# A change to a kernel

A Trainium2 kernel in raw Bass. Each change is traced through the code before it is run; then its result is given, and at the end why.

## The inputs

From the reference program:

~~~python
D_MODEL = 1024
BATCH = 1
SEQ = 512
DEPTH = 1
PLE_DIM = 256
D_FF = 2816
N_HEADS = 8
N_KV_HEADS = 2
HEAD_DIM = 64
HEADS_PER_GROUP = N_HEADS // N_KV_HEADS
NSA_WIDTH = N_HEADS * HEAD_DIM
KV_WIDTH = N_KV_HEADS * HEAD_DIM
S5_WIDTH = D_MODEL - NSA_WIDTH
S5_GROUP = 16
S5_GROUPS = S5_WIDTH // S5_GROUP
S5_STATE = 64
CMP_LEN = 32
CMP_STRIDE = 16
CMP_HIDDEN = 256
SEL_BLOCK = 64
SEL_TOPK = 16
WINDOW = 512
Q_BLOCK = 128
ROPE_THETA = 10000.0
RMS_EPS = 1e-6
NEG = -1e30
BIG = 1e9
IN_COLS = NSA_WIDTH + 6 * KV_WIDTH + 3 * N_HEADS + S5_WIDTH
DEPTH_2 = 2
D_RG = D_MODEL
RG_HEADS = 8
RG_HEAD_DIM = D_RG // RG_HEADS
D_ML = D_MODEL
ML_HEADS = 4
ML_HEAD_DIM = D_ML // ML_HEADS
D_MIX = D_RG + D_ML
D_IN = 2 * D_RG + 3 * D_ML
CONV_WIDTH = 4
RG_C = 8.0
ML_CHUNK = 128
EPS = 1e-6
_drawn_inputs = setup_inputs
def setup_inputs(seed=0):
    out = dict(first_inputs(seed))
    for name, value in second_inputs(seed + 1).items():
        if name != "x":
            out[name + "_2"] = value
    return out
def setup_inputs(seed=0):
    import zlib
    import numpy as np
    out = dict(_drawn_inputs(seed))
    spreads = {}
    factors = {'norm_ffn1': 2.755,
     'norm_mix': 3.773,
     'cmp_pe_k': 8.0,
     'cmp_pe_v': 3.057,
     's5_a_re': 64.0,
     's5_a_im': 2.874,
     's5_log_dt': 2.899,
     's5_b_re': 4.05,
     's5_b_im': 4.067,
     's5_c_re': 4.102,
     's5_c_im': 4.021,
     's5_b_glu': 8.0,
     'norm_ffn2': 3.112,
     'norm_ple': 6.803,
     'norm_g_2': 8.0,
     'rg_conv_b_2': 5.302,
     'rg_w_a_2': 2.871,
     'rg_b_a_2': 23.766,
     'rg_b_x_2': 8.0,
     'ml_conv_b_2': 8.0,
     'ml_w_if_2': 8.0,
     'ml_norm_g_2': 8.0,
     'final_g_2': 8.15}
    for name, (base, spread) in spreads.items():
        noise = np.random.default_rng([zlib.crc32(name.encode()), seed]).standard_normal(out[name].shape)
        drawn = base * np.exp(spread * noise) if base else spread * noise
        out[name] = jnp.asarray(drawn.astype(out[name].dtype))
    for name, factor in factors.items():
        out[name] = (out[name] * factor).astype(out[name].dtype)
    return out
~~~

## The kernel

This version passes the check below. Parts that the changes do not touch are left out, as marked.

~~~python
import itertools
from contextlib import ExitStack
import numpy as np
import concourse.bass as bass
from concourse import mybir
ALU = mybir.AluOpType
ACT = mybir.ActivationFunctionType
F32 = mybir.dt.float32
F32R = mybir.dt.float32r
AXX = mybir.AxisListType.X
P = 128
T = 512
KD = 8
NEG = -1e30
EPS = 1e-6
# ... lines 16 to 73 left out
    spots, at = [], 0
    for k, n in enumerate(sizes):
        at = 0 if at + n > space else at
        spots.append((at, tuple(j for j in range(max(0, k - 12), k) if spots[j][0] < at + n and at < spots[j][0] + sizes[j])))
# ... lines 78 to 82 left out
    def up(self, *name):
        self.n += self.step
        self.value[name] = self.n
        return self.sem, self.step
    def at(self, *name):
        if not name:
            return self.sem, max(self.value.values(), default=self.step)
        if self.dry:
            return self.sem, self.value.get(name, self.step)
        return self.sem, self.value[name]
    def name(self, *name):
        self.value[name] = self.n
# ... lines 95 to 97 left out
    def then_inc(self, sem, n):
        return self
# ... lines 100 to 102 left out
    def wait_ge(self, sem, value):
        if value > self.seen.get(sem.name, 0):
            self.seen[sem.name] = value
            if self.e is not None:
                self.e.wait_ge(sem, value)
# ... lines 108 to 125 left out
        self.reciprocal = e.reciprocal if e else _nothing
# ... lines 127 to 142 left out
M_, A_, S_ = ALU.mult, ALU.add, ALU.subtract
# ... lines 144 to 249 left out
def program(nc, D, out):
    ctx = ExitStack()
    with ctx:
        def sem(name):
            return ctx.enter_context(nc.semaphore(name))
        at = [0]
# ... lines 256 to 263 left out
        H = tiles_(sb("H", KD * T))
        at_tmp = at[0]
        TMP = tiles_(sb("TMP", 4 * T))
        SQ = tiles_(sb("SQ", 2 * T))
        ACC = sb("ACC", T)[:, :]
        TMPH = tiles_(place("TMPH", at_tmp, 7 * T, F32R))
        NRM = tiles_(place("NRM", at_tmp, 7 * T))
        RSf = sb("RS", 2 * T)
        RS, RR = RSf[:, 0:T], RSf[:, T:2 * T]
        CONST = sb("CONST", NCONST)
        VEC = sb("VEC", NVEC)
        MOD = sb("MOD", 48)
        GS = sb("GS", 40)
        TOK = sb("TOK", 8)[:, :]
# ... lines 278 to 290 left out
        YRH, YRL = tiles_(place("YRH", at_ar, 8 * T, F32R)), tiles_(place("YRL", at_ar + 8224, 8 * T, F32R))
# ... lines 292 to 301 left out
        def vec(name, i=None, n=1):
            a, w = VEC_AT[name]
            return VEC[:, a:a + w] if i is None else VEC[:, a + i:a + i + n]
        COS, SIN, IDENT, ONES, ROT = (const(n) for n in ("cos", "sin", "ident", "ones", "rot"))
# ... lines 306 to 318 left out
        P_, A, V, G = Sig(sem("s_pe_done")), Sig(sem("s_act_done")), Sig(sem("s_dve_done")), Sig(sem("s_pool_done"))
        HI, LO = Sig(sem("s_weights_hi")), Sig(sem("s_weights_lo"))
        raw_sem = [sem(f"s_raw_landed{i}") for i in range(NLAND)]
        ada_sem = [sem(f"s_ada_slot{i}") for i in range(2)]
        s_out = sem("s_out")
# ... lines 324 to 342 left out
        def split_order():
# ... lines 344 to 346 left out
            for used in range(1, len(order) + 1):
                ready = []
                while nxt < len(splits):
                    k = place_of[splits[nxt]][0]
                    over = [k - NLAND, *raw_spot[k][1], *(place_of[splits[o]][0] for o in half_spot[nxt][1])]
                    if max(over) >= used:
                        break
# ... lines 354 to 362 left out
        def hi_of(name, i):
            k, o, n = place_of[name, i]
            return WHI[:, half_spot[o][0]:half_spot[o][0] + n]
        def lo_of(name, i):
            k, o, n = place_of[name, i]
            return WLO[:, half_spot[o][0]:half_spot[o][0] + n]
        def rows(v, b):
            return v.rearrange("p (a b) -> p a b", b=b)
        bank_of = {}
        ring = []
        def take(pe, *name):
            b, sig, by = ring.pop(0)
            if sig is not None:
                pe.wait_ge(*sig.at(*by))
            bank_of[name] = b
            return PS[b], b
        def give(b, sig, *by):
            ring.append((b, sig, by))
        def bank(*name):
            return PS[bank_of.get(name, 0)]
# ... lines 383 to 394 left out
        TW1, TW2 = AR[:, 8448:9472], SQ[:, :, :].rearrange("p a t -> p (a t)")
# ... lines 396 to 398 left out
        HT = T // 2
# ... lines 400 to 433 left out
        S5T = [SQ[:, 0, :], SQ[:, 1, :], RR, ACC]
# ... lines 435 to 466 left out
        OG = [TMP[:, 0, :], TMP[:, 1, :], SQ[:, 0, :], SQ[:, 1, :], RS, RR, TMP[:, 2, :], TMP[:, 3, :]]
        GB = XR[:, 0, :]
        FE, FC, EE, MM, NM, ZR = (XR[:, i, :] for i in range(1, 7))
        LNF = XR[:, 7, :]
        WB = [XR[:, 0, :], XR[:, 1, :]]
        SUM = [XR[:, 3, :], ACC]
        SBF = [XR[:, 6, :], XR[:, 7, :], XR[:, 6, :]]
        def weighed(h, j):
            return SUM[h % 2] if j == 0 else SBF[j - 1]
# ... lines 476 to 481 stand in the diff
            for h in range(4):
                if h:
                    yield "open", h
                for j in range(3):
                    yield "score", h, j
                if h == 0:
                    yield "open", h
                else:
                    yield "finish", h - 1
# ... lines 491 to 499 left out
            yield "finish", 3
            yield "gated", 2
        def pe_program(e):
            pe = PE(e)
            ring[:] = [(b, None, ()) for b in range(7)]
            def mm(o, l, r, start, stop):
                return pe.matmul(o, l, r, start=start, stop=stop, skip_group_check=True)
            def dense3(o, name, i, xh, xl, ready, off=0, start=True, stop=True):
                n = place_of[name, i][2] // P
                hi, lo = rows(hi_of(name, i), P), rows(lo_of(name, i), P)
                for ks in (range(n - 1), (n - 1,)):
                    for k in ks:
                        pe.wait_ge(*HI.at(name, i))
                        pe.wait_ge(*ready(off + k)[0])
                        mm(o, hi[:, k, :], xh[off + k], start and k == 0, False)
                        pe.wait_ge(*LO.at(name, i))
                        mm(o, lo[:, k, :], xh[off + k], False, False)
                    for k in ks:
                        pe.wait_ge(*ready(off + k)[1])
                        t = mm(o, hi[:, k, :], xl[off + k], False, stop and k == n - 1)
# ... lines 520 to 526 left out
            def colsum(st):
                pe.wait_ge(*G.at("sq", st, 7))
# ... lines 529 to 531 left out
                mm(STAT[:, :], ONES, ACC, True, True).then_inc(*P_.up("colsum", st))
            def s5_weights():
                for z, src in enumerate((ATr, ATi)):
                    ps, b = take(pe, "s5_a", z)
                    pe.wait_ge(*V.at("s5_at"))
                    for y4 in range(4):
                        t = pe.transpose(ps[:, P * y4:P * y4 + P], src[:, 4 * y4:4 * y4 + 4, :].rearrange("p a b -> p (a b)"), IDENT)
# ... lines 539 to 548 left out
            def ffn(z):
# ... lines 550 to 565 left out
                P_.name("end", z)
# ... lines 567 to 573 left out
            def w_out(m, ks, first, last):
                hi, lo = rows(hi_of("w_out", m), P), rows(lo_of("w_out", m), P)
                o = w_out_banks[m][0][:, :]
                for k in ks:
                    pe.wait_ge(*HI.at("w_out", m))
                    pe.wait_ge(*A.at("part", k))
                    mm(o, hi[:, k, :], OH[:, k, :], first and k == ks[0], False)
                    pe.wait_ge(*LO.at("w_out", m))
                    mm(o, lo[:, k, :], OH[:, k, :], False, False)
                for k in ks:
                    pe.wait_ge(*V.at("part", k))
                    t = mm(o, hi[:, k, :], OL[:, k, :], False, last and k == ks[-1])
                if last:
                    t.then_inc(*P_.up("w_out", m))
            hc_banks, v_banks, out_bank = {}, {}, {}
            for step, *at_ in mix_order():
                if step == "u":
                    give(w_in(at_[0]), V, "u", at_[0])
                elif step == "rt":
                    ps, b = take(pe, "rt")
                    pe.wait_ge(*V.at("rs", "mix"))
                    for j in range(4):
                        t = pe.transpose(ps[:, P * j:P * j + P], RS[:, P * j:P * j + P], IDENT)
# ... lines 597 to 695 left out
                elif step == "v":
# ... lines 697 to 700 left out
                    hi, lo = rows(hi_of("w_inV", z), 280), rows(lo_of("w_inV", z), 280)
# ... lines 702 to 823 left out
            for m in range(KD):
                if m in (0, 3):
                    c = m // 3
                    hi, lo = rows(hi_of("w_ple", c), T), rows(lo_of("w_ple", c), T)
# ... lines 828 to 846 left out
            def square_sum(name, early, last, early_done, last_done):
                ps, b = take(pe, "square_sum", name)
                pe.wait_ge(*early_done)
                for j in range(4):
                    mm(ps[:, j:j + 1], early[:, P * j:P * j + P], ONES[:, 0:1], j == 0, False)
                pe.wait_ge(*last_done)
                for j in range(4):
                    t = mm(ps[:, j:j + 1], last[:, P * j:P * j + P], ONES[:, 0:1], False, True)
                t.then_inc(*P_.up("square_sum", name))
                give(b, V, "ms", name)
            def spread(name, at_):
                ps, b = take(pe, "spread", name)
                pe.wait_ge(*V.at("rstd", name))
                for j in range(4):
                    t = mm(ps[:, P * j:P * j + P], TOK[:, at_ + j:at_ + j + 1].to_broadcast([P, P]), IDENT, True, True)
                t.then_inc(*P_.up("spread", name))
                return b
# ... lines 864 to 891 left out
            pe.wait_ge(*A.at("sq", "l0", 7))
            for j in range(4):
                t = mm(ps[:, 2 * j:2 * j + 2], SQ[:, 1, P * j:P * j + P], GAIN_PAIR, False, True)
            t.then_inc(*P_.up("square_sum", "l0"))
# ... lines 896 to 898 left out
            for l in range(2):
# ... lines 900 to 918 left out
                for k in range(8):
                    for c, (ps, b) in zip(first, bs):
                        hi, lo = rows(hi_of(*c), P), rows(lo_of(*c), P)
                        pe.wait_ge(*HI.at(*c))
                        pe.wait_ge(*A.at("hn", st, k))
                        mm(ps[:, :], hi[:, k, :], HNHk[k], k == 0, False)
                        pe.wait_ge(*LO.at(*c))
# ... lines 926 to 943 left out
                for c in range(2):
                    for h in (2 * c, 2 * c + 1):
                        for z in range(2):
                            name = ("ml_wqk", 4 * l + 2 * z + c)
                            hi, lo = rows(hi_of(*name), 256), rows(lo_of(*name), 256)
                            for mt in range(2):
                                m = 2 * h + mt
                                ps, b = take(pe, "qk2", l, z, m)
                                cols = slice(P * mt, P * mt + P)
                                for kk in range(2):
                                    k, x = 2 * (h % 2) + kk, 2 * h + kk
                                    pe.wait_ge(*HI.at(*name))
                                    pe.wait_ge(*A.at("xhi", l, x))
                                    mm(ps[:, :], hi[:, k, cols], XHI[x], kk == 0, False)
                                    pe.wait_ge(*LO.at(*name))
                                    mm(ps[:, :], lo[:, k, cols], XHI[x], False, False)
                                for kk in range(2):
                                    k, x = 2 * (h % 2) + kk, 2 * h + kk
                                    pe.wait_ge(*V.at("xlo", l, x))
                                    t = mm(ps[:, :], hi[:, k, cols], XLO[x], False, kk == 1)
# ... lines 964 to 968 left out
                def values(c):
                    name = ("ml_wv", 2 * l + c)
                    w = rows(raw_of(*name), 256)
# ... lines 972 to 1006 left out
                for j in range(4):
                    t = pe.transpose(ps[:, P * j:P * j + P], EE[:, P * j:P * j + P], IDENT)
# ... lines 1009 to 1011 left out
                for step, h, *j in cell_order(l):
                    if step == "open":
                        r = slice(32 * h, 32 * h + 2)
# ... lines 1015 to 1042 left out
                    elif step == "finish":
                        ps, b = take(pe, "cell_out", l, h, 0)
                        pe.wait_ge(*G.at("summed", l, h, 3))
                        mm(ps[:, :], ONES, SUM[h % 2], True, True).then_inc(*P_.up("den", l, h))
# ... lines 1047 to 1052 left out
                for m in range(8):
                    b = proj(4, m)
                    give(b, A, "ml_z", l, m)
                    if m % 2 == 0:
                        ps, b = take(pe, "rh", l, m // 2)
                        pe.wait_ge(*G.at("sqo", l, m // 2))
                        mm(ps[:, :], ONES, OG[m], True, True).then_inc(*P_.up("rh", l, m // 2))
                        give(b, V, "rh_ms", l, m // 2)
                P_.name("proj_done", l)
                yh = [YRH[:, k, :] for k in range(8)] + HNHk
                yl = [YRL[:, k, :] for k in range(8)] + HNLk
                bo = {}
# ... lines 1065 to 1077 stand in the diff
            todo = split_order()
            def hi_next(n=1):
                for name, i in itertools.chain(*itertools.islice(todo, n)):
                    o = place_of[name, i][1]
                    act.wait_ge(*raw_in(name, i))
                    for over in half_spot[o][1]:
                        act.wait_ge(*P_.at(*splits[over]))
                    act.activation(hi_of(name, i), raw_of(name, i), ACT.Copy).then_inc(*HI.up(name, i))
            def load_x(k):
                act.dma_start(H[:, k:k + 1, :], D["xT"][:, k:k + 1, :]).then_inc(*loaded(f"x{k}").up())
# ... lines 1088 to 1094 left out
            def square(st, k, dst, **how):
                act.activation(dst, H[:, k, :], ACT.Square, **how).then_inc(*A.up("sq", st, k))
            def sq_free(st, k):
                if k > 2:
                    act.wait_ge(*G.at("sq", st, k - 2))
                elif st in before:
                    act.wait_ge(*P_.at(*before[st]))
            before = {"mix": ("colsum", "n1"), "n2": ("mixed",), "ple": ("colsum", "n2"), "l0": ("colsum", "ple"),
                      "l1": ("rh", 0, 3), "fin": ("rh", 1, 3)}
            def split_x(st, gain, k):
                act.wait_ge(*h_of(st, k))
                act.wait_ge(*loaded("vecs").at())
                act.activation(HNH[:, k, :], H[:, k, :], ACT.Copy, scale=vec(gain, k)).then_inc(*A.up("hn", st, k))
            def post(st, gain, k):
                split_x(st, gain, k)
                sq_free(st, k)
                square(st, k, SQ[:, k % 2, :] if k else ACC)
            def rs_sqrt(st):
                act.wait_ge(*V.at("ms", st))
                act.activation(RS, RS, ACT.Sqrt).then_inc(*A.up("rs_sqrt", st))
            for k in range(KD):
                split_x("n1", "norm_ffn1", k)
            for k in range(KD):
                sq_free("n1", k)
                square("n1", k, SQ[:, k % 2, :] if k else ACC)
                if k in (0, 1):
                    hi_next()
            def s5_params():
                dt, x, th, k, r, cs, sn, t1 = (sm(i) for i in range(8))
                act.wait_ge(*loaded("vecs").at())
                act.activation(dt, vec("log_dt"), ACT.Exp).then_inc(*A.up("s5_dt"))
# ... lines 1126 to 1135 left out
            def side(z, half, i):
                if z == "a":
# ... lines 1138 to 1140 left out
                    if (half, i) == (0, 11):
                        y = LA[:, 0:16]
                        act.activation(y, vec("rg_lam"), ACT.Abs).then_inc(*A.up("sp_abs"))
# ... lines 1144 to 1148 left out
            def ffn(z):
                st, nxt = FFNS[z]
                for half in range(2):
                    for mi in range(11):
# ... lines 1153 to 1161 left out
                        act.activation(HIDH[:, mi, :], TMP[:, q, :], ACT.Copy).then_inc(*A.up("hid", z, half, mi))
# ... lines 1163 to 1169 left out
                A.name("end", z)
            ffn("a")
            def stage_end(z):
                for s in (P_, A, V, G):
                    act.wait_ge(*s.at("end", z))
            stage_end("a")
            act.dma_start(AR[:, 19072:19456], D["small_w"]).then_inc(*loaded("small_w").up())
            for step, *at_ in mix_order():
# ... lines 1178 to 1181 left out
                elif step == "rt":
                    act.wait_ge(*P_.at("rt"))
                    act.activation(RT, bank("rt")[:, :].rearrange("p (j x) -> p j x", j=4)[:, :, 0], ACT.Copy).then_inc(*A.up("rt"))
                    act.activation(MASK[:, 0:P], IDENT, ACT.Copy)
                    act.activation(MASK[:, P:2 * P], const("causal"), ACT.Copy).then_inc(*A.up("mask"))
# ... lines 1187 to 1205 left out
                elif step == "hidden":
                    z, = at_
                    for mt in range(2):
                        act.wait_ge(*P_.at("hidden", z, mt))
                        act.activation(HIDc[:, mt, 0:62], bank("hidden", z, mt)[:, 0:62], ACT.Copy).then_inc(*A.up("hidc", z, mt))
                elif step == "compressed":
                    z, = at_
                    act.wait_ge(*P_.at("compressed", z))
                    if z == 0:
                        act.activation(KCC[:, 0:62], bank("compressed", 0)[:, 0:62], ACT.Copy).then_inc(*A.up("compressed", 0))
                    else:
                        for g in range(2):
                            for a in range(2):
                                r = slice(32 * g + 64 * a, 32 * g + 64 * a + 31)
                                act.activation(VC[r, 64 * g:64 * g + 64], bank("compressed", 1)[r, 64 * g:64 * g + 64], ACT.Copy).then_inc(*A.up("compressed", 1))
                elif step == "v":
                    z, tt = at_
                    if z:
# ... lines 1224 to 1226 left out
                        act.activation(VT[:, tt, :], ps[:, 0:256], ACT.Copy, scale=RT[:, tt:tt + 1]).then_inc(*A.up("vt", tt))
                        act.activation(GX[:, tt, :], ps[:, 256:280], ACT.Copy, scale=RT[:, tt:tt + 1]).then_inc(*A.up("gx", tt))
# ... lines 1229 to 1324 left out
            def gate_values(l):
# ... lines 1326 to 1328 left out
                act.activation(GV, bank("gv", l)[:, 0:256].rearrange("p (a b) -> p a b", b=32), ACT.Copy).then_inc(*A.up("gv", l))
            gate_values(0)
            def root(dst, name, **how):
                act.wait_ge(*V.at("ms", name))
                act.activation(dst, dst, ACT.Sqrt, **how).then_inc(*A.up("root", name))
            root(TOK[:, 4:8], "final", scale=1.0 / 1024)
            root(TOK[:, 0:4], "l0")
            def rs_copy(name, nth):
                act.wait_ge(*P_.at("spread", name))
                act.activation(RS, bank("spread", name)[:, :], ACT.Copy).then_inc(*A.up("rs_copy", nth))
            for l in range(2):
# ... lines 1340 to 1342 left out
                for k in range(KD):
                    act.wait_ge(*V.at("scaled", l, k))
                    act.wait_ge(*(P_.at("out2_done", 0) if l else P_.at("ple_done")))
                    act.activation(HNH[:, k, :], NRM[:, k % 7, :], ACT.Identity,
                                   bias=MOD[:, 24 * l + k:24 * l + k + 1]).then_inc(*A.up("hn", st, k))
# ... lines 1348 to 1358 left out
                def gates(hh):
                    for z, (dst, bn) in enumerate(((RX, "rg_b_a"), (IX, "rg_b_x"))):
                        act.wait_ge(*P_.at("rg_gate", l, z, hh))
                        act.activation(dst[:, hh, :], bank("rg_gate", l, z, hh)[:, :], ACT.Sigmoid,
                                       bias=vec(bn, 8 * l + hh)).then_inc(*A.up("rg_gate", l, z, hh))
                hi_next(5)
                for hh in range(8):
# ... lines 1366 to 1371 left out
                    act.activation(XP[hh % 2][:, 3:515], bank("w_in2", 40 * l + hh)[:, :], ACT.Copy).then_inc(*A.up("xp", l, hh))
                    if hh > 2:
                        gates(hh - 3)
                for m in range(8):
# ... lines 1376 to 1380 left out
                    act.activation(XM[:, m, 3:515], bank("w_in2", 40 * l + 16 + m)[:, :], ACT.Copy).then_inc(*A.up("xm", l, m))
# ... lines 1382 to 1391 left out
                    act.activation(CX[:, m, :], RX[:, m, :], ACT.Square).then_inc(*A.up("rg_sq", l, m))
                for m in range(8):
                    act.wait_ge(*V.at("rg_u", l, m))
                    act.activation(CX[:, m, :], CX[:, m, :], ACT.Sqrt, scale=-1.0).then_inc(*A.up("rg_sqrt", l, m))
                def xhi(m):
# ... lines 1397 to 1401 left out
                    act.activation(XHI[m], XC[:, m, :], ACT.Copy).then_inc(*A.up("xhi", l, m))
# ... lines 1403 to 1411 left out
                for h in range(4):
                    for z in range(2):
                        for mt in range(2):
# ... lines 1415 to 1417 left out
                            act.activation((Q2, K2)[z][:, m, :], bank("qk2", l, z, m)[:, :], ACT.Copy).then_inc(*A.up("qk2", l, z, m))
# ... lines 1419 to 1422 left out
                def values(c):
                    for tt in range(4):
                        act.wait_ge(*P_.at("v2", l, tt, c))
                        act.wait_ge(*P_.at("qk2_done", l))
                        act.activation(V2[:, tt, T * c:T * c + T], bank("v2", l, tt, c)[:, :], ACT.Copy).then_inc(*A.up("v2", l, tt, c))
                if l == 0:
                    act.activation(ONE[:, :], ONES, ACT.Copy).then_inc(*A.up("one"))
                values(0)
                act.wait_ge(*P_.at("if", l))
                act.activation(GB, bank("if", l)[:, :], ACT.Identity, bias=vec("b_if", l)).then_inc(*A.up("gb", l))
# ... lines 1433 to 1449 left out
                act.activation(ET, bank("et", l)[:, :].rearrange("p (j h x) -> p j h x", j=4, h=4)[:, :, :, 0], ACT.Copy).then_inc(*A.up("et", l))
                def gated(h):
                    for m in (2 * h, 2 * h + 1):
                        act.wait_ge(*G.at("og", l, m))
                        act.activation(OG[m], Q2[:, m, :], ACT.Square).then_inc(*A.up("og_sq", l, m))
                for step, h, *j in cell_order(l):
# ... lines 1456 to 1475 left out
                    elif step == "finish":
# ... lines 1477 to 1479 left out
                for m in range(8):
                    act.wait_ge(*G.at("rg_y", l, m))
                    act.wait_ge(*P_.at("cells", l))
                    act.activation(YRH[:, m, :], Y[:, m, :], ACT.Copy).then_inc(*A.up("yh", l, m))
# ... lines 1484 to 1486 left out
                for m in range(8):
# ... lines 1488 to 1491 left out
                    if m % 2 == 0:
                        act.wait_ge(*V.at("rh_ms", l, m // 2))
                        act.activation(RH[:, m // 2, :], RH[:, m // 2, :], ACT.Sqrt).then_inc(*A.up("rh", l, m // 2))
                for m in range(8):
                    act.wait_ge(*V.at("normed", l, m))
                    act.wait_ge(*P_.at("proj_done", l))
                    act.activation(HNH[:, m, :], Q2[:, m, :], ACT.Copy).then_inc(*A.up("yh", l, 8 + m))
# ... lines 1499 to 1515 stand in the diff
            def lo_next(n=1):
                for name, i in itertools.chain(*itertools.islice(todo, n)):
                    dve.wait_ge(*HI.at(name, i))
                    dve.tensor_tensor(lo_of(name, i), raw_of(name, i), f32(hi_of(name, i)), S_).then_inc(*LO.up(name, i))
            def stt(o, a, s, b, op0, op1):
                return dve.scalar_tensor_tensor(out=o, in0=a, scalar=s, in1=b, op0=op0, op1=op1)
            def mine():
                dve.wait_ge(*V.now())
            def hnl(st, gain, k):
                dve.wait_ge(*A.at("hn", st, k))
                stt(HNL[:, k, :], H[:, k, :], vec(gain, k), f32(HNH[:, k, :]), M_, S_).then_inc(*V.up("hn", st, k))
            def rs(st):
                dve.wait_ge(*P_.at("colsum", st))
                mine()
                dve.tensor_scalar(RS, STAT[:, :], 1.0 / 1024, EPS, M_, A_).then_inc(*V.up("ms", st))
                dve.wait_ge(*A.at("rs_sqrt", st))
                dve.reciprocal(RS, RS).then_inc(*V.up("rs", st))
# ... lines 1533 to 1537 left out
            def s5_params():
                dt, x, th, k, r, cs, sn, t1, t2, arr, aii, br, bi, den, are, aim = (sm(i) for i in range(16))
                lr, li = vec("a_re"), vec("a_im")
# ... lines 1541 to 1558 left out
                for a, c in ((th, c1), (r, c2), (r, c3)):
                    mine()
                    stt(r, k, -c, a, M_, A_).then_inc(*V.up("s5"))
# ... lines 1562 to 1577 left out
                dve.reciprocal(den, den).then_inc(*V.up("s5"))
# ... lines 1579 to 1613 left out
                for z, o in enumerate((SAr, SAi)):
# ... lines 1615 to 1619 left out
                for j in range(4):
                    r = slice(32 * j, 32 * j + 32)
                    dve.tensor_copy(THRU[r, :, r], bank("s5_thru")[r, :].rearrange("p (y o) -> p y o", o=P)[:, :, r]).then_inc(*V.up("s5_thru", j))
                yield
                dve.wait_ge(*G.at("sq", "n1", 7))
# ... lines 1625 to 1628 left out
                while d < P:
# ... lines 1630 to 1633 left out
                    cw, sw = TC[:, :, d - 1:d].to_broadcast(sh), TSN[:, :, d - 1:d].to_broadcast(sh)
# ... lines 1635 to 1641 left out
            def softplus_neg(dst, x):
# ... lines 1643 to 1652 left out
                dve.reciprocal(z, z).then_inc(*V.up("softplus"))
# ... lines 1654 to 1662 left out
                stt(dst, acc, 2.0, t1, M_, A_).then_inc(*V.up("softplus"))
# ... lines 1664 to 1666 left out
            def modulation(n):
                for c in itertools.islice(modulated, n):
# ... lines 1669 to 1671 left out
                    dve.tensor_tensor_reduce(out=w, in0=w, in1=CB, scale=1.0, scalar=0.0, op0=M_, op1=A_,
                                             accum_out=MOD[:, c:c + 1]).then_inc(*V.up("ada", c))
# ... lines 1674 to 1933 left out
            for l in range(2):
                g = GS[:, 8 * l:8 * l + 8]
                mine()
                dve.tensor_scalar(g, MOD[:, 24 * l + 8:24 * l + 16], 1.0, None, A_).then_inc(*V.up("mod"))
# ... lines 1938 to 1940 left out
            def mean_square(dst, name):
                dve.wait_ge(*P_.at("square_sum", name))
                mine()
                dve.tensor_scalar(dst, bank("square_sum", name)[:, 0:4], 1.0 / 1024, EPS, M_, A_).then_inc(*V.up("ms", name))
            def rstd(dst, name):
                dve.wait_ge(*A.at("root", name))
                dve.reciprocal(dst, dst).then_inc(*V.up("rstd", name))
                mine()
            dve.wait_ge(*P_.at("square_sum", "l0"))
            dve.tensor_scalar(TOK[:, 0:4], sums[:, 0], 1.0 / 1024, EPS, M_, A_).then_inc(*V.up("ms", "l0"))
            mine()
            stt(TOK[:, 4:8], TOK[:, 0:4], 1024 * EPS, sums[:, 1], M_, A_).then_inc(*V.up("ms", "final"))
            rstd(TOK[:, 4:8], "final")
            rstd(TOK[:, 0:4], "l0")
            def rstd_last(st):
                mean_square(TOK[:, 0:4], st)
                rstd(TOK[:, 0:4], st)
            for l in range(2):
# ... lines 1959 to 1961 left out
                def low_half(k):
                    dve.wait_ge(*A.at("hn", st, k))
                    stt(HNL[:, k, :], NRM[:, k % 7, :], MOD[:, 24 * l + k:24 * l + k + 1], f32(HNH[:, k, :]), A_, S_).then_inc(*V.up("hn", st, k))
                for k in range(KD):
# ... lines 1966 to 1970 left out
                    dve.wait_ge(*P_.at("spread", name))
                    stt(NRM[:, k % 7, :], H[:, k, :], gain, bank("spread", name)[:, :], M_, M_).then_inc(*V.up("scaled", l, k))
# ... lines 1973 to 1978 left out
                def conv(dst, x, kind, m, *name):
                    cw = lambda i: vec(kind + "_conv_w", 32 * l + 8 * i + m)
                    dve.tensor_scalar(dst, x[:, 3:3 + T], cw(3), vec(kind + "_conv_b", 8 * l + m), M_, A_).then_inc(*V.up(*name))
                    for i in range(3):
                        mine()
                        stt(dst, x[:, i:i + T], cw(i), dst, M_, A_).then_inc(*V.up(*name))
                lo_next(5)
                for hh in range(8):
# ... lines 1987 to 1990 left out
                    if l == 0:
                        dve.wait_ge(*A.at("rs_copy", 0))
                        stt(H[:, hh, :], H[:, hh, :], vec("norm_final", hh), RS, M_, M_).then_inc(*V.up("h_final", hh))
# ... lines 1994 to 1998 left out
                for m in range(8):
                    lo_next()
                    dve.wait_ge(*A.at("rg_sq", l, m))
                    stt(CX[:, m, :], CX[:, m, :], 1.0, TMP[:, m % 4, :], A_, M_).then_inc(*V.up("rg_u", l, m))
# ... lines 2003 to 2029 left out
                stt(FE, bank("sel_f", l)[:, :], 0.0, LNF, ALU.min, S_).then_inc(*V.up("fe", l))
# ... lines 2031 to 2038 left out
                lo_row = vec("lo_row")
                def minus_rows(z, *name):
                    dve.tensor_scalar(ROW_HALF, MM, 1.0, None, M_).then_inc(*V.up("row_half", l, z))
                    mine()
                    stt(ROWS[:, z, :], f32(ROW_HALF), lo_row, MM, M_, S_).then_inc(*V.up(*name))
# ... lines 2044 to 2049 left out
                for step, h, *j in cell_order(l):
                    if step == "score":
# ... lines 2052 to 2070 left out
                        stt(weighed(h, j)[:, P * j:T], bank("score", l, h, j)[:, P * j:T], 1.0 / 16, WB[q][:, P * j:T], M_, M_).then_inc(*V.up("score", l, h, j))
                    elif step == "gate_out":
                        lo_next()
                    elif step == "finish":
# ... lines 2075 to 2079 left out
                        dve.reciprocal(em, em).then_inc(*V.up("reciprocal", l, h))
# ... lines 2081 to 2083 left out
                for m in range(8):
                    dve.wait_ge(*A.at("yh", l, m))
                    dve.tensor_tensor(YRL[:, m, :], Y[:, m, :], f32(YRH[:, m, :]), S_).then_inc(*V.up("yl", l, m))
                lo_next(2)
                for m in range(8):
                    lo_next()
                    h = m // 2
                    if m % 2 == 0:
                        dve.wait_ge(*P_.at("rh", l, h))
                        dve.tensor_scalar(RH[:, h, :], bank("rh", l, h)[:, :], 1.0 / 256, EPS, M_, A_).then_inc(*V.up("rh_ms", l, h))
                        dve.wait_ge(*A.at("rh", l, h))
                        dve.reciprocal(RH[:, h, :], RH[:, h, :]).then_inc(*V.up("rh", l, h))
                        mine()
                    stt(Q2[:, m, :], Q2[:, m, :], vec("ml_norm_g", 8 * l + m), RH[:, h, :], M_, M_).then_inc(*V.up("normed_", l, m))
                    mine()
                    dve.wait_ge(*A.at("ml_z", l, m))
                    dve.tensor_tensor(Q2[:, m, :], Q2[:, m, :], K2[:, m, :], M_).then_inc(*V.up("normed", l, m))
                for m in range(8):
                    dve.wait_ge(*A.at("yh", l, 8 + m))
# ... lines 2103 to 2120 stand in the diff
                pool.wait_ge(*G.now())
            for k in range(4, KD):
                pool.wait_ge(*loaded(f"x{k}").at())
            pool.dma_start(CONST[:, :], D["consts"]).then_inc(*loaded("consts").up())
            pool.dma_start(AR[:, 4096:5120], D["s5_bc"][:, 0:1024]).then_inc(*loaded("s5_bc").up())
            pool.dma_start(AR[:, 0:2048], D["s5_bc"][:, 1024:3072]).then_inc(*loaded("s5_bc").up())
            pool.memset(RR, 0.0).then_inc(*G.up("s5_zero"))
            def sq(st, ks):
                for k in ks:
                    pool.wait_ge(*A.at("sq", st, k))
                    mine()
                    pool.tensor_tensor(ACC, ACC, SQ[:, k % 2, :], A_).then_inc(*G.up("sq", st, k))
# ... lines 2133 to 2139 left out
            sq("n1", range(1, KD))
            sq("mix", range(1, KD))
            G.name("end", "a")
            for s in (P_, A, V, G):
                pool.wait_ge(*s.at("end", "a"))
            for step, *at_ in mix_order():
                if step == "drive":
                    b, j = at_
                    t16 = 2 * b + j
                    vr, vi = V_[b % 2][:, j, 0:HT], V_[b % 2][:, j, HT:T]
                    pool.wait_ge(*V.at("drive", t16))
                    pool.tensor_tensor(vr, vr, S5T[j][:, HT:T], A_).then_inc(*G.up("drive_re", t16))
                    pool.tensor_tensor(vi, vi, S5T[j][:, 0:HT], S_).then_inc(*G.up("drive_im", t16))
                elif step == "back":
# ... lines 2154 to 2162 left out
                    pool.tensor_tensor(f2(S5T[j][:, 0:HT]), f2(v[:, 0:HT]), s2, M_).then_inc(*G.up("back_re", t16))
# ... lines 2164 to 2178 left out
            G.name("end", "mix")
            sq("n2", range(1, KD))
            for s in (P_, A, V, G):
                pool.wait_ge(*s.at("end", "mix"))
# ... lines 2183 to 2187 left out
            sq("ple", range(1, KD))
            for m in range(1, KD - 1):
                sq("l0", (m,))
# ... lines 2191 to 2193 left out
            for l in range(2):
# ... lines 2195 to 2232 left out
                for step, h, *j in cell_order(l):
# ... lines 2234 to 2240 left out
                        j, = j
                        s = SUM[h % 2][:, P * j:T]
                        pool.wait_ge(*V.at("score", l, h, j))
                        pool.wait_ge(*P_.at("sums", l, h, 0))
                        mine()
                        pool.tensor_tensor(s, s, weighed(h, j)[:, P * j:T], A_).then_inc(*G.up("summed", l, h, j))
                    elif step == "gated":
# ... lines 2248 to 2261 stand in the diff
                for over in sorted({*raw_spot[k][1], *range(max(k - NLAND, 0), k - NLAND + 1)}):
                    before, j, _, was_split = order[over]
                    sp.wait_ge(*(LO if was_split else P_).at(before, j))
                sp.dma_start(raw_of(name, i), D[name] if i is None else D[name][i]).then_inc(raw_sem[k % NLAND], 16)
# ... lines 2266 to 2275 stand in the diff
            s.n, s.dry = 0, False
        block = ctx.enter_context(nc.Block())
        block.sync(sp_program)
        block.scalar(act_program)
        block.vector(dve_program)
        block.gpsimd(pool_program)
        block.tensor(pe_program)
# ... lines 2283 to 2287 left out
def _consts():
# ... lines 2289 to 2300 left out
    tok = np.arange(4)[None, :, None] * P + i[:, None, None]
    end = np.arange(32)[None, None, :] * 16 + 31
    ok = (end <= tok) & (np.arange(32)[None, None, :] < 31)
    c["cneg"] = np.where(ok, 0.0, NEG).reshape(P, 128)
    c["c01"] = ok.astype(np.float32).reshape(P, 128)
    for z, n in enumerate(("sel_i", "sel_f")):
# ... lines 2307 to 2311 left out
def _layout(I):
    f = np.float32
    A = {}
# ... lines 2315 to 2334 left out
        A[n] = np.concatenate([_tiles(a[512 * k:512 * k + 512], 256) for k in range(4)], 0)
    bc = np.zeros((P, 3072), f)
    for z, n in enumerate(("s5_b_re", "s5_b_im")):
# ... lines 2338 to 2341 left out
    for z, n in enumerate(("s5_c_re", "s5_c_im")):
# ... lines 2343 to 2368 left out
    A["w_out2"] = np.concatenate([_tiles(I["w_out_2"][l], P).reshape(8, P, 2, 1024).transpose(0, 2, 1, 3).reshape(16, P, 1024)
# ... lines 2370 to 2374 left out
    V = {
# ... lines 2376 to 2382 left out
        "ml_norm_g": two(I["ml_norm_g_2"]), "final_g": _cols(I["final_g_2"]), "b_if": bif,
# ... lines 2384 to 2391 left out
    I = {k: np.asarray(v) for k, v in inputs.items()}
# ... lines 2393 to 2402 left out
~~~

## The check

Each version is built for the chip and then run in the instruction-level simulator with its race detector on. The run must end, and the outputs must be finite and agree with the reference within bounds. A version can fail by a data race, a semaphore race, a deadlock, NaN or inf, wrong values, a read of memory that it has not written, or a refusal by the build. The simulator fills memory that was never written with NaN and refuses most reads of bytes that still belong to an earlier tile.

## Change 1, to the kernel above

~~~diff
--- before.py
+++ after.py
@@ -476,6 +476,7 @@
         AB = XR[:, 2, :]
         RH = XR
         OUT = ar(0, 8, T)
+        HALVES = (slice(0, HT), slice(HT, T))
         def head_em(h):
             return TMP[:, 2 + h % 2, :]
         def cell_order(l):
@@ -1065,13 +1066,51 @@
                 for m, c in OUT2:
                     if c == 0:
                         bo[m] = take(pe, "out2", l, m)
+                    if (l, m, c) == (1, KD - 1, 1):
+                        break
                     dense3(bo[m][0][:, :], "w_out2", 16 * l + 2 * m + c, yh, yl,
                            lambda k: (A.at("yh", l, k), V.at("yl", l, k)), 8 * c, c == 0, c == 1)
                     if c:
                         give(bo[m][1], V, "h", ("l1", "fin")[l], m)
                 P_.name("out2_done", l)
-            square_sum("fin", ACC, SQ[:, 1, :], G.at("sq", "fin", 6), A.at("sq", "fin", 7))
-            spread("fin", 0)
+            def fin_sum(h):
+                ps, b = take(pe, "fin_sum", h)
+                pe.wait_ge(*G.at("sq", "fin", 6))
+                for j in range(2):
+                    cols = slice(P * (2 * h + j), P * (2 * h + j) + P)
+                    mm(ps[:, j:j + 1], ACC[:, cols], ONES[:, 0:1], j == 0, False)
+                pe.wait_ge(*A.at("sq_last", h))
+                for j in range(2):
+                    cols = slice(P * (2 * h + j), P * (2 * h + j) + P)
+                    t = mm(ps[:, j:j + 1], SQ[:, 1, cols], ONES[:, 0:1], False, True)
+                t.then_inc(*P_.up("fin_sum", h))
+            def fin_spread(h):
+                ps, b = take(pe, "fin_spread", h)
+                pe.wait_ge(*V.at("rstd_last", h))
+                for j in range(2):
+                    t = mm(ps[:, P * j:P * j + P], TOK[:, 2 * h + j:2 * h + j + 1].to_broadcast([P, P]), IDENT, True, True)
+                t.then_inc(*P_.up("fin_spread", h))
+            last = ("w_out2", 31)
+            hi, lo = rows(hi_of(*last), P), rows(lo_of(*last), P)
+            pe.wait_ge(*HI.at(*last))
+            pe.wait_ge(*LO.at(*last))
+            for h, cols in enumerate(HALVES):
+                o = bo[KD - 1][0][:, cols]
+                for ks in (range(7), (7,)):
+                    for k in ks:
+                        pe.wait_ge(*A.at("yh", 1, 8 + k))
+                        mm(o, hi[:, k, :], yh[8 + k][:, cols], False, False)
+                        mm(o, lo[:, k, :], yh[8 + k][:, cols], False, False)
+                    for k in ks:
+                        pe.wait_ge(*V.at("yl", 1, 8 + k))
+                        t = mm(o, hi[:, k, :], yl[8 + k][:, cols], False, k == 7)
+                    if h and len(ks) > 1:
+                        fin_sum(0)
+                t.then_inc(*(P_.up(*last) if h else P_.up("out2_half")))
+            P_.name("out2_done", 1)
+            fin_spread(0)
+            fin_sum(1)
+            fin_spread(1)
             P_.name("end", "all")
         def act_program(e):
             act = ACTe(e)
@@ -1499,17 +1538,34 @@
                 nst = ("l1", "fin")[l]
                 for m, c in OUT2:
                     hi_next()
-                    if c == 0:
+                    if c == 0 or (l, m) == (1, KD - 1):
                         continue
                     act.wait_ge(*V.at("h", ("l1", "fin")[l], m))
                     sq_free(nst, m)
                     square(nst, m, SQ[:, m % 2, :] if m else ACC)
-            root(TOK[:, 0:4], "fin")
-            rs_copy("fin", 1)
+            def square_last(h):
+                act.wait_ge(*V.at("h_last", h))
+                act.wait_ge(*G.at("sq", "fin", KD - 3))
+                act.activation(SQ[:, 1, HALVES[h]], H[:, KD - 1, HALVES[h]], ACT.Square).then_inc(*A.up("sq_last", h))
+            def root_last(h):
+                act.wait_ge(*V.at("ms_last", h))
+                act.activation(TOK[:, 2 * h:2 * h + 2], TOK[:, 2 * h:2 * h + 2], ACT.Sqrt).then_inc(*A.up("root_last", h))
+            def rs_last(h):
+                act.wait_ge(*P_.at("fin_spread", h))
+                act.activation(RS[:, HALVES[h]], bank("fin_spread", h)[:, 0:HT], ACT.Copy).then_inc(*A.up("rs_last", h))
+            def store(h, ks):
+                for k in ks:
+                    act.wait_ge(*V.at("out", k, h))
+                    act.dma_start(out[:, k:k + 1, HALVES[h]], OUT[:, k:k + 1, HALVES[h]]).then_inc(s_out, 16)
+            square_last(0)
+            root_last(0)
+            square_last(1)
+            rs_last(0)
+            root_last(1)
+            rs_last(1)
             A.name("end", "all")
-            for k in range(0, KD, 2):
-                act.wait_ge(*V.at("out", k))
-                act.dma_start(out[:, k:k + 1, :], OUT[:, k:k + 1, :]).then_inc(s_out, 16)
+            store(0, range(0, KD, 2))
+            store(1, range(0, KD, 2))
         def dve_program(e):
             dve = DVEe(e)
             todo = split_order()
@@ -2103,18 +2159,35 @@
                     dve.tensor_tensor(HNL[:, m, :], Q2[:, m, :], f32(HNH[:, m, :]), S_).then_inc(*V.up("yl", l, 8 + m))
                 for m, c in OUT2:
                     lo_next()
-                    if c:
+                    if c and (l, m) != (1, KD - 1):
                         dve.wait_ge(*P_.at("w_out2", 16 * l + 2 * m + 1))
                         stt(H[:, m, :], bank("out2", l, m)[:, :], MOD[:, 24 * l + 16 + m:24 * l + 17 + m], H[:, m, :], M_,
                             A_).then_inc(*V.up("h", ("l1", "fin")[l], m))
-            rstd_last("fin")
+            def last_tile(h):
+                dve.wait_ge(*(P_.at("w_out2", 31) if h else P_.at("out2_half")))
+                stt(H[:, KD - 1, HALVES[h]], bank("out2", 1, KD - 1)[:, HALVES[h]], MOD[:, 24 + 16 + KD - 1:24 + 16 + KD],
+                    H[:, KD - 1, HALVES[h]], M_, A_).then_inc(*V.up("h_last", h))
+            def ms_last(h):
+                tok = TOK[:, 2 * h:2 * h + 2]
+                dve.wait_ge(*P_.at("fin_sum", h))
+                dve.tensor_scalar(tok, bank("fin_sum", h)[:, 0:2], 1.0 / 1024, EPS, M_, A_).then_inc(*V.up("ms_last", h))
+                dve.wait_ge(*A.at("root_last", h))
+                dve.reciprocal(tok, tok).then_inc(*V.up("rstd_last", h))
+            def finish(h, ks):
+                dve.wait_ge(*P_.at("w_out2", 30))
+                dve.wait_ge(*P_.at("fin_spread", h))
+                mine()
+                for k in ks:
+                    stt(OUT[:, k, HALVES[h]], H[:, k, HALVES[h]], vec("final_g", k), bank("fin_spread", h)[:, 0:HT], M_,
+                        M_).then_inc(*V.up("out", k, h))
+            last_tile(0)
+            ms_last(0)
+            last_tile(1)
+            finish(0, (0, 1))
+            ms_last(1)
+            finish(0, (2, 4, 5, 6))
+            finish(1, (0, 1, 2, 4, 5, 6))
             V.name("end", "all")
-            for s in (P_, A, V, G):
-                dve.wait_ge(*s.at("end", "all"))
-            for k in range(KD):
-                if k % 4 != 3:
-                    dve.wait_ge(*P_.at("spread", "fin"))
-                    stt(OUT[:, k, :], H[:, k, :], vec("final_g", k), bank("spread", "fin")[:, :], M_, M_).then_inc(*V.up("out", k))
         def pool_program(e):
             pool = POOLe(e)
             def mine():
@@ -2248,14 +2321,15 @@
                         gated(h)
                 gated(3)
                 sq(("l1", "fin")[l], range(1, KD - 1))
+            pool.wait_ge(*P_.at("w_out2", 30))
+            for h, cols in enumerate(HALVES):
+                for k in (3, 7):
+                    pool.wait_ge(*V.at("h_last", h))
+                    pool.tensor_scalar(OUT[:, k, cols], H[:, k, cols], vec("final_g", k), None, M_).then_inc(*G.up("out_", k, h))
+                    mine()
+                    pool.wait_ge(*A.at("rs_last", h))
+                    pool.tensor_tensor(OUT[:, k, cols], OUT[:, k, cols], RS[:, cols], M_).then_inc(*G.up("out", k, h))
             G.name("end", "all")
-            for s in (P_, A, V, G):
-                pool.wait_ge(*s.at("end", "all"))
-            for k in range(3, KD, 4):
-                pool.tensor_scalar(OUT[:, k, :], H[:, k, :], vec("final_g", k), None, M_).then_inc(*G.up("out_", k))
-                mine()
-                pool.wait_ge(*A.at("rs_copy", 1))
-                pool.tensor_tensor(OUT[:, k, :], OUT[:, k, :], RS, M_).then_inc(*G.up("out", k))
         def sp_program(e):
             sp = SPe(e)
             for k, (name, i, n, split) in enumerate(order):
@@ -2266,10 +2340,11 @@
                 if k == 0:
                     for x in range(1, KD, 2):
                         sp.dma_start(H[:, x:x + 1, :], D["xT"][:, x:x + 1, :]).then_inc(*loaded(f"x{x}").up())
-            for k in range(1, KD, 2):
-                sp.wait_ge(*(G if k % 4 == 3 else V).at("out", k))
-                sp.dma_start(out[:, k:k + 1, :], OUT[:, k:k + 1, :]).then_inc(s_out, 16)
-            sp.wait_ge(s_out, 16 * KD)
+            for h, cols in enumerate(HALVES):
+                for k in (1, 5, 3, 7):
+                    sp.wait_ge(*(G if k % 4 == 3 else V).at("out", k, h))
+                    sp.dma_start(out[:, k:k + 1, cols], OUT[:, k:k + 1, cols]).then_inc(s_out, 16)
+            sp.wait_ge(s_out, 32 * KD)
         for run in (pe_program, act_program, dve_program, pool_program, sp_program):
             run(None)
         for s in SIGS:
~~~

### Trace

1. The diff, hunk by hunk.
- Hunk 1: adds `HALVES`, columns 0:256 and 256:512 (`HT = T // 2`).
- Hunk 2 (PE): leaves the `OUT2` loop at (l, m, c) = (1, 7, 1). Chunk ("w_out2", 31) is redone in two column halves of bank `bo[7]`. `square_sum`/`spread` become `fin_sum(h)`/`fin_spread(h)`, four `take`s. New signals `out2_half`, `fin_sum`, `fin_spread`.
- Hunk 3 (ACT): tile 7 is squared per half into `SQ[:, 1]`; root of `TOK` pairs; `RS` halves; eight half stores.
- Hunk 4 (DVE): `last_tile(h)` reads the out2 bank per half and updates `H[:, 7]`; `ms_last`, `finish`; the "end", "all" barrier is removed.
- Hunk 5 (Pool): `OUT` tiles 3 and 7 per half; barrier removed, a wait on ("w_out2", 30) added.
- Hunk 6 (SP): eight half stores; final wait `32 * KD`.

2. The break. Chunk index 16·1 + 2·7 + 1 = 31 matches `last`. `OUT2` is defined in lines left out. If (7, 1) were not its last entry, later chunks would never be signalled and `at` would fail on a missing name; the added code assumes it is last, and the printed lines do not contradict that. `bo[7]` is taken at (7, 0), whose `dense3` opens the group with `start` true over all 512 columns.

3. The PE order in the halves, by hand. h = 0: `o = bo[7][0][:, 0:256]`; k = 0..6 hi and lo on `yh`, then hi on `yl`, then k = 7. That is 24 matmuls; the last carries `P_.up("out2_half")`. h = 1: `o = bo[7][0][:, 256:512]`; 14 + 7 = 21 matmuls for k = 0..6, then `fin_sum(0)`, then 3 matmuls for k = 7, the last with `P_.up("w_out2", 31)`. All have `start` False and add onto chunk 30's sums; no `first_mm` touches this bank in between, so the arithmetic holds. `t` inside `fin_sum` is local and does not disturb the outer `t`.

4. The DVE read of half 0. `last_tile(0)` waits `P_.at("out2_half")` and then runs `stt(H[:, 7, 0:256], bank("out2", 1, 7)[:, 0:256], ...)`. Shape of the bank: 512 fp32 = 2 KiB per partition, so both halves are one bank, all 128 partitions, all four quadrants.

5. Is that read ordered against the h = 1 matmuls into columns 256:512? Their waits are `A.at("yh", 1, 8 + k)` and `V.at("yl", 1, 8 + k)`. All were already met in h = 0, and `wait_ge` drops any value not above `self.seen`. So the 21 matmuls follow the `out2_half` increment with no wait at all. The first PE wait that depends on the DVE read is `A.at("sq_last", 0)` inside `fin_sum(0)` (through `V.at("h_last", 0)`), and it comes after those 21 matmuls. In the other direction DVE waits only for `out2_half`, not for ("w_out2", 31). The Trainium skill, page "PSUM — Partial Sum Buffer", states that two engines on the same bank and quadrant at once raise a collision error whether they touch the same bytes or disjoint columns, and that guarding must be by bank and quadrant, not by address. The read by VectorE and the 21 TensorE writes meet exactly that description: unordered, same bank, same quadrants.

6. The rest of that bank. The three k = 7 matmuls of h = 1 come after `fin_sum(0)`'s wait on `sq_last` 0, hence after the DVE read finished. `last_tile(1)` waits ("w_out2", 31), attached to the last matmul; the Trainium skill, page "TensorE: Matmul & The Clock Gate", states matmuls start and end in program order. These two pairs are ordered.

7. Bank ring. The ring starts with 7 banks. Each out2 tile m = 0..6 gives its bank back with `V, "h", "fin", m`; `bo[7]` is never given. The four new `take`s each pop an entry with its release wait, and none of the four is given back, so `fin_sum` 0, `fin_spread` 0, `fin_sum` 1 and `fin_spread` 1 sit in four distinct banks, none `bo[7]`. The old tail needed two pops; the ring depth at this point depends on lines left out, but up to six entries are available by the printed gives.

8. Two readers of one spread bank. `rs_last(0)` on ACT waits `P_.at("fin_spread", 0)` and reads `bank("fin_spread", 0)[:, 0:256]`. `finish(0, (0, 1))` on DVE waits the same signal and reads the same columns. Nothing orders them. In the old code DVE read the spread bank only after `A.at("end", "all")`, which was named after `rs_copy("fin", 1)`; that barrier is gone. The PSUM page counts ScalarE read against VectorE read on one bank as a collision too. The same holds for h = 1 between `rs_last(1)` and `finish(1, ...)`. This is a second conflict, later than step 5.

9. Deadlock? PE: half 0, part of half 1, `fin_sum(0)` needs `sq_last` 0. ACT: `square_last(0)` needs `h_last` 0, which needs only `out2_half`. `ms_last(0)` needs `fin_sum` 0 and `root_last` 0; ACT runs `root_last(0)` second. PE finishes 31, DVE `last_tile(1)`, ACT `square_last(1)`, PE `fin_spread(0)` (needs `rstd_last` 0, done), `fin_sum(1)`, DVE `finish(0, (0, 1))`, `ms_last(1)`, ACT `rs_last(0)`, `root_last(1)`, PE `fin_spread(1)`. The chain has no cycle.

10. `SQ[:, 1]` and `ACC`. The old `sq_free("fin", 7)` waited `G.at("sq", "fin", 5)`; `square_last` waits `KD - 3` = 5, the last Pool read of that slot. `fin_sum` waits `G.at("sq", "fin", 6)` before reading `ACC`. In `fin_sum`, `j == 0` clears the bank's bits, j = 1 overwrites column 1, the second pair accumulates: correct sums. `square_last(1)` writes columns 256:512 while `fin_sum(0)` reads 0:256, disjoint SBUF bytes.

11. `TOK`. `ms_last` drops `mine()`; the earlier DVE writes to `TOK[:, 0:4]` are covered if `finish`'s or earlier `mine()` calls lie between, and for h = 0 the l1 `rstd` ends in `mine()`. h = 0 uses columns 0:2, h = 1 columns 2:4, disjoint from what `fin_spread(0)` reads.

12. `OUT` without the barrier. `OUT = ar(0, 8, T)` lies in `AR`; which buffers it overlaps is in lines left out. Writers now wait ("w_out2", 30) plus `h_last` or `fin_spread`. Pool's h = 0 writes can run while PE still reads `HNHk`/`HNLk` for half 1; whether those overlap `OUT` is not printed. Pool's read of `H[:, 3]` is covered by `h_last`, a later DVE count.

13. Store count. ACT: k = 0, 2, 4, 6 × 2 halves; SP: k = 1, 5, 3, 7 × 2 halves. 16 DMAs × 16 = 256 = `32 * KD`. DVE signals `out` for 0, 1, 2, 4, 5, 6 in both halves, Pool for 3 and 7; every waited name exists.

14. Weighing. Step 5 is a missing order present on every schedule: the VectorE read of columns 0:256 of `bo[7]` against 21 TensorE writes to columns 256:512 of the same bank. Step 8 adds an unordered ACT/DVE pair on the spread banks afterwards. No deadlock or count error was found. The forecast is a PSUM bank conflict reported as a data race, first at `last_tile(0)`.

Verdict before the run: it fails with a data race (chance of passing: 7 in 100).

### Result

The version failed with a data race.

~~~text
PsumBankConflict: PSUM bank conflict (core 0): DVE READ(PS4) and the earlier PE WRITE(PS4) both use PSUM bank 4, partitions 0-31, and nothing orders them: the earlier instruction is PE instruction #8076 and engine DVE is only synchronized with PE instructions through #8057.
Prior Instruction I-16436 :  PE Matmult out=[dt.float32@PS4_set+256:[[512, 128], [1, 256]]] in=[dt.float32r@HNL_65_set+2304:[[4096, 128], [1, 256]], dt.float32r@WHI_67_set+1536:[[4224, 128], [1, 128]]] start_tensor_calc=False stop_tensor_calc=False tile_size=(128, 128) tile_position=(0, 0) 
Current Instruction I-6156 : DVE TensorScalarPtr wait:S[s_pe_done]>=692 out=[dt.float32@H_49_set+3584:[[4096, 128], [1, 256]]] in=[dt.float32@PS4_set:[[512, 128], [1, 256]], dt.float32@MOD_58_set+47:[[48, 128], [1, 1]], dt.float32@H_49_set+3584:[[4096, 128], [1, 256]]] op0=AluOpType.mult reverse0=False op1=AluOpType.add reverse1=False apply_transpose=False is_tensor_scalar_addr=False is_scalar_tensor_tensor=True is_tensor_tensor_scan=False negate_second_output=False  update:S[s_dve_done]++1
~~~

## Trying a fix

Step 5 found this: `last_tile(0)` is the DVE read of PS4, and its `out2_half` wait reaches PE only through #8057, while #8076 writes PS4+256. PE must wait for `h_last` 0 before half 1. Step 8's unordered ACT and DVE reads of both spread banks are mended too.

~~~diff
--- before.py
+++ after.py
@@ -1097,4 +1097,6 @@
             for h, cols in enumerate(HALVES):
                 o = bo[KD - 1][0][:, cols]
+                if h:
+                    pe.wait_ge(*V.at("h_last", 0))
                 for ks in (range(7), (7,)):
                     for k in ks:
@@ -2177,4 +2179,5 @@
                 dve.wait_ge(*P_.at("w_out2", 30))
                 dve.wait_ge(*P_.at("fin_spread", h))
+                dve.wait_ge(*A.at("rs_last", h))
                 mine()
                 for k in ks:
~~~

Half 1 now starts after the DVE read of half 0, which needs only `out2_half`, so no cycle arises. `finish(h)` reads a spread bank after `rs_last(h)`; ACT reaches `rs_last(0)` once `last_tile(1)` is done, and `rs_last(1)` once `ms_last(1)` is done, both earlier in the DVE order. Bank use and counts stay the same. The remaining risk is a hidden overlap of `OUT` with some buffer in the left-out lines, now that the barriers are gone; passing is more likely than not. Chance of passing: 84 in 100.

The patched version passed the check.

The run confirms that with both waits the tail passes the check; no run tested the `finish` hunk alone, and the patched version was not run on a chip. It cures the fault: a wait on `h_last` 0 now lies between the read of half 0 and the writes of half 1. It gives up the overlap of that read with PE's half 1, but `square_last(0)` can still overlap half 1.

## Why change 1 failed

The deciding rule is in the Trainium skill, page "PSUM — Partial Sum Buffer": two engines must not use one bank and quadrant at once, even on disjoint columns. Before the change, DVE read the whole bank only after `P_.at("w_out2", 16 * l + 2 * m + 1)`. The rule covers two readers as well; there the removed `A.at("end", "all")` wait kept DVE behind the `RS` copy. By that page, a chip running the failing version would raise a collision error where the two accesses overlap in time and could return wrong data to the reader (not run).

The trace in hindsight. Step 5 decided it: 14 + 7 = 21 matmuls into columns 256:512 with no wait on the DVE read, and the reported write is the 19th of them. Step 2 assumed `OUT2` ends at (7, 1); the passing run fits that. Steps 7 and 12 rested on left-out lines, the ring depth and what `OUT` overlaps. The ring was deep enough, since `ring.pop(0)` runs while the program is built, and the check found no conflict over `OUT` in the patched version. The failing run stopped before the readers of step 8. The patched version orders them by `A.at("rs_last", h)` in `finish`, so no run shows whether the check would have reported that pair.

To carry over. When a matmul output tile is split into column halves so that one half is read early, check whether both halves lie in one PSUM bank and quadrant; if so, the read must be ordered against the other half's matmuls, or each half needs its own bank.
